# A change to a kernel

A Trainium2 kernel in Tile. Each change is traced through the code before it is run; then its result is given, and at the end why.

## The inputs

From the reference program:

~~~python
D_MODEL = 1024
BATCH = 1
SEQ = 256
DEPTH = 2
N_MIXERS = 4
EPS = 1e-6
Q_BLOCK = 128
CHUNK = 128
MLA_HEADS = 8
MLA_NOPE = 128
MLA_ROPE = 64
MLA_V = 128
MLA_Q_LORA = 384
MLA_KV_LORA = 256
ROPE_THETA = 10000.0
DIFF_HEADS = 8
DIFF_HD = D_MODEL // (2 * DIFF_HEADS)
MLSTM_HEADS = 8
MLSTM_QK = D_MODEL // 2 // MLSTM_HEADS
MLSTM_V = D_MODEL // MLSTM_HEADS
RET_HEADS = D_MODEL // 256
RET_QK = 256
RET_V = 2 * D_MODEL // RET_HEADS
FFN_HIDDEN = 2816
CONV_W = 3
DEPTH_2 = 1
HEAD_DIM = 64
MOBA_HEADS = 8
MOBA_BLOCK = 256
MOBA_TOPK = 3
DSA_HEADS = 8
DSA_MAX_TOPK = 256
IDX_HEADS = 8
IDX_DIM = 64
N_GROUPS = 4
EXPERTS_PER_GROUP = 8
N_EXPERTS = N_GROUPS * EXPERTS_PER_GROUP
EXPERT_TOPK = 2
EXPERT_FF = 512
DISPATCH_BLOCK = 256
Q_CHUNK = 128
RMS_EPS = 1e-6
NEG = -1e30
MOBA_WIDTH = MOBA_HEADS * HEAD_DIM
DSA_WIDTH = DSA_HEADS * HEAD_DIM
IDX_SCALE = (IDX_HEADS * IDX_DIM) ** -0.5
IN_COLS = sum(IN_SIZES)
SPLIT_POINTS = tuple(int(v) for v in np.cumsum(IN_SIZES)[:-1])
def setup_inputs(seed=0):
    out = dict(first_inputs(seed))
    for name, value in second_inputs(seed + 1).items():
        if name != "x":
            out[name + "_2"] = value
    return out
def setup_inputs(seed=0):
    import zlib
    import numpy as np
    out = dict(_drawn_inputs(seed))
    spreads = {}
    factors = {'ffn_conv_b': 3.262,
     'diff_subln_g': 3.859,
     'g_mix_2': 4.96,
     'g_ffn_2': 4.033,
     'b_group_2': 8.0,
     'b_expert_2': 8.0,
     'g_final_2': 2.836}
    for name, (base, spread) in spreads.items():
        noise = np.random.default_rng([zlib.crc32(name.encode()), seed]).standard_normal(out[name].shape)
        drawn = base * np.exp(spread * noise) if base else spread * noise
        out[name] = __import__('jax').numpy.asarray(drawn.astype(out[name].dtype))
    for name, factor in factors.items():
        out[name] = (out[name] * factor).astype(out[name].dtype)
    return out
~~~

## The kernel

This version passes the check below. Parts that the changes do not touch are left out, as marked.

~~~python
import itertools
import math
from contextlib import ExitStack, contextmanager
import numpy as np
import concourse.bass as bass
import concourse.tile as tile
from concourse import mybir
from concourse._compat import with_exitstack
FT = mybir.dt.float32
FR = mybir.dt.float32r
BF = mybir.dt.bfloat16
I32 = mybir.dt.int32
U32 = mybir.dt.uint32
AF = mybir.ActivationFunctionType
OP = mybir.AluOpType
AX = mybir.AxisListType
SB, KB = 4, 2
SLOTS = "eewww1ww023"
D = 1024
T = 256
# ... lines 21 to 24 left out
IDX_SCALE = 512 ** -0.5
# ... lines 26 to 47 left out
class Net:
# ... lines 49 to 65 left out
    def ps(self, shape=(512,)):
        return self.t(self.pp, (512,), FT, "ps", 8)
# ... lines 68 to 87 left out
    def wsplit(self, raw, n, *where, eng=None):
        hi, lo = self.pair(n, *where)
        v = lambda x: x
        if len(raw.shape) > 2:
            sh = raw.shape[1:]
            if len(sh) == 2:
                v = lambda x: x.rearrange("p (a b) -> p a b", a=sh[0])
            else:
                v = lambda x: x.rearrange("p (a b c) -> p a b c", a=sh[0], b=sh[1])
        self.nc.scalar.activation(v(hi), raw, AF.Copy)
        (eng or self.nc.vector).tensor_sub(v(lo), raw, v(hi).bitcast(FT))
        return hi, lo
    def mm3(self, out, a, b, start, stop):
        mm = self.nc.tensor.matmul
        mm(out, a[0], b[0], start=start, stop=False)
        mm(out, a[0], b[1], start=False, stop=False)
        mm(out, a[1], b[0], start=False, stop=stop)
    def bcast(self, pool, src, n=D, tag="gb"):
        t = self.t(pool, (n,), FT, tag, 1)
        self.nc.sync.dma_start(t, src.partition_broadcast(128))
        return t
    def newton(self, ssq, n):
        v = self.nc.vector
        x = self.small(n)
        v.tensor_scalar(x, ssq, 2.0 ** 26 / 128, EPS * 2.0 ** 26, op0=OP.mult, op1=OP.add)
        y = self.small(n)
        t = self.small(n)
        v.tensor_scalar(y.bitcast(I32), x.bitcast(I32), -0.5, float(0x5F3759DF - 2 ** 31), op0=OP.mult, op1=OP.add)
        for i in range(3):
# ... lines 117 to 121 left out
            v.scalar_tensor_tensor(y, t, -3.0 * (1, 4, 256)[i], y, op0=OP.add, op1=OP.mult)
        return y
    def rsqrt(self, ssq, n):
        v = self.nc.vector
        x, q, y, t = [self.small(n) for _ in range(4)]
        self.nc.scalar.activation(q, ssq, AF.Sqrt, scale=1.0 / 128, bias=self.eps)
        v.tensor_scalar(x, ssq, 1.0 / 128, EPS, op0=OP.mult, op1=OP.add)
# ... lines 129 to 131 left out
        v.tensor_scalar(t, t, -0.5, 1.5, op0=OP.mult, op1=OP.add)
        v.tensor_mul(y, y, t)
        return y
    def rstd_begin(self, s):
        self.nc.vector.tensor_scalar(s[:, 2:3], s[:, 0:1], EPS, None, op0=OP.add)
    def root(self, s):
        self.nc.scalar.activation(s[:, 4:5], s[:, 1:2], AF.Sqrt, bias=s[:, 2:3])
        self.nc.vector.tensor_scalar(s[:, 3:4], s[:, 1:2], s[:, 2:3], -0.5, op0=OP.add, op1=OP.mult)
    def rstd_end(self, s, rooted=False):
# ... lines 141 to 146 left out
        v.scalar_tensor_tensor(y, t, 1.5, y, op0=OP.add, op1=OP.mult)
        return y
    def square(self, p, s, i, j=None):
        j = self.t(self.dp, (512,), BF, "junk", 1) if j is None else j
        self.nc.scalar.activation(j, p, AF.Square, scale=1.0 / 32.0, accum_out=s[:, i:i + 1])
# ... lines 152 to 157 left out
    def settled(self):
        with ExitStack() as s:
            for x in self.after:
                s.enter_context(self.tc.issue_after(x))
            yield
    def evac(self, ps, hi, lo):
        a = self.nc.scalar.activation(hi, ps, AF.Copy)
        d = self.nc.vector.tensor_sub(lo, ps, hi.bitcast(FT))
        return a.ins, d.ins
    def transposed(self, y, n, hi, lo, b):
        for k0 in range(0, n, 4):
            m = min(4, n - k0)
            p = self.ps()
            for k in range(m):
                self.nc.tensor.transpose(p[:, k * 128:(k + 1) * 128], y[:, (k0 + k) * 128:(k0 + k + 1) * 128], self.ident)
            pv = p.rearrange("p (k t) -> p k t", k=4)[:, :m]
            sl = lambda x: x[:, k0:k0 + m, b * 128:(b + 1) * 128]
            x = self.evac(pv, sl(hi), sl(lo))
# ... lines 176 to 178 left out
    def gain(self, src, eng=None):
        self.gp = self.t(self.dp, (D,), FT, "gain", 1)
# ... lines 181 to 183 left out
    def gained(self, b, eng):
        w = [self.t(self.np, (512,), FT, f"nu{n}", 2) for n in range(2)]
        for n in range(2):
            if eng[n]:
                sl = slice(n * 512, (n + 1) * 512)
# ... lines 189 to 192 left out
    def diag(self, r):
        dg = self.t(self.np, (128,), FT, "dg", 2)
        self.nc.vector.tensor_scalar(dg, self.ident, r, None, op0=OP.mult)
        return dg
    def turned(self, w, dg):
        q = [self.ps().rearrange("p (k t) -> p k t", k=4) for _ in range(2)]
# ... lines 199 to 201 left out
    def spun(self, w, r):
        self.nc.vector.tensor_scalar(w[0], w[0], r, None, op0=OP.mult)
        self.nc.scalar.activation(w[1], w[1], AF.Copy, scale=r)
        q = [self.ps().rearrange("p (k t) -> p k t", k=4) for _ in range(2)]
        for k in range(8):
            self.nc.tensor.transpose(q[k // 4][:, k % 4], w[k // 4][:, k % 4 * 128:(k % 4 + 1) * 128], self.ident)
        return q
    def hi(self, q, xT, b, i):
        return self.nc.scalar.activation(xT[0][:, 4 * i:4 * i + 4, b * 128:(b + 1) * 128], q[i], AF.Copy)
    def lo(self, q, xT, b, i):
        sl = lambda x: x[:, 4 * i:4 * i + 4, b * 128:(b + 1) * 128]
        return self.nc.vector.tensor_sub(sl(xT[1]), q[i], sl(xT[0]).bitcast(FT))
    def both(self, q, xT, b):
        for i in range(2):
            a, d = self.hi(q, xT, b, i), self.lo(q, xT, b, i)
        self.after = [x.ins for x in (self.pool_ins, a, d)]
    def first(self, gnext):
        nc = self.nc
        xT = self.xt()
        with self.phase("np") as self.np, self.ordered():
            self.table(AF.Sqrt)
            s = [self.small(8) for _ in range(2)]
            w, dg = [], []
            for b in range(2):
                for i, p in enumerate(self.halves(self.h[:, b])):
# ... lines 227 to 235 left out
    def finish(self, accs, g, gnext, work, steady=True):
        nc, v, h = self.nc, self.nc.vector, self.h
        sl = [slice(0, 512), slice(512, 1024)]
# ... lines 239 to 244 left out
        with self.ordered():
            sa, sh, u = [[self.small(8) for _ in range(2)] for _ in range(2)] + [[[None, None], [None, None]]]
            def mul(b, n):
                u[b][n] = self.t(self.np, (512,), FT, f"nu{n}", 2)
                v.tensor_mul(u[b][n], accs[b][n], g[:, sl[n]])
            def add(b, r, n):
                v.scalar_tensor_tensor(h[:, b, sl[n]], u[b][n], r, h[:, b, sl[n]], op0=OP.mult, op1=OP.add)
# ... lines 252 to 258 left out
            for n in range(2):
                add(0, r3, n)
# ... lines 261 to 274 left out
            for i in range(2):
                self.hi(q0, xT, 0, i)
                early(xT, 0, i, 0)
                add(1, r2, i)
                self.square(h[:, 1, sl[i]], sh[1], i)
            w1 = self.gained(1, (nc.gpsimd, nc.gpsimd))
            for i in range(2):
                self.lo(q0, xT, 0, i)
# ... lines 283 to 290 left out
            for i in range(2):
                a = self.hi(q1, xT, 1, i)
                early(xT, 1, i, 0)
                d = self.lo(q1, xT, 1, i)
                early(xT, 1, i, 1)
            self.after = [x.ins for x in (self.pool_ins, a, d)]
        with self.settled():
# ... lines 298 to 303 left out
    def out_split(self, k, *where, eng=None):
        _, tiles, pieces, *_ = self.o
        pieces[k] = self.wsplit(tiles[k // 4][:, (k % 4) * D:(k % 4 + 1) * D], D, *where, eng=eng)
    def out_mm(self, ks, bs=(0, 1), ns=(0, 1)):
        aT, _, pieces, accs, done = self.o
        ks = list(ks)
        if not accs:
            accs.extend(self.acc() for _ in range(2))
        for b in bs:
            for n in ns:
                for k in ks:
                    a = [x[:, k, b * 128:(b + 1) * 128] for x in aT]
                    self.mm3(accs[b][n], a, [x[:, n * 512:(n + 1) * 512] for x in pieces[k]], k == 0, k == 7)
# ... lines 317 to 339 left out
    def setup(self):
# ... lines 341 to 344 left out
        keep = lambda shape, tag, dt=FT: self.t(self.cp, shape, dt, tag, 1)
# ... lines 346 to 348 left out
        self.h = self.t(self.hp, (2, D), FT, "h", 1)
# ... lines 350 to 352 left out
        c = self.t(self.cp, (C_PM,), FT, "consts", 1)
        nc.sync.dma_start(c, self.ins["consts"][:, :C_PM])
        nc.sync.dma_start(self.h[:, 1], xv[:, 1])
        self.dense, self.perm = self.t(self.dp, (C_N - C_COS,), FT, "dense", 1), self.t(self.dp, (128,), FR, "perm", 1)
        self.ranks = self.t(self.dp, (2, 128), BF, "ranks", 1)
        self.ident, self.io = c[:, C_ID:C_ID + 128], c[:, C_IO:C_IO + 128]
# ... lines 359 to 362 left out
    def pipe(n, *stages, drain=()):
        state = {}
        for t in range(n + len(stages) - 1):
            if 0 <= t - n < len(drain):
                drain[t - n]()
            for lag, stage in enumerate(stages):
                if 0 <= t - lag < n:
                    state[t - lag] = stage(t - lag, state.get(t - lag))
    def late_consts(self):
        raw = self.t(self.lp, (3, 128), FT, "raw", 1)
        for t, at, n in ((raw.rearrange("p a b -> p (a b)"), C_PM, 384), (self.dense, C_COS, C_N - C_COS)):
            self.nc.sync.dma_start(t, self.ins["consts"][:, at:at + n])
        self.nc.gpsimd.tensor_copy(self.perm, raw[:, 0])
# ... lines 376 to 388 stand in the diff
        self.nc.gpsimd.memset(z, 0.0)
        for j in range(2):
            r = slice(64 * (1 - j), 64 * (1 - j) + 64)
            for x in out[j]:
                self.nc.gpsimd.tensor_copy(x[r], z[r])
        return out
    def rope_split(self, ps, out):
        v = self.nc.vector
        u = self.A((T,), "ru")
        def put(w):
            v.tensor_add(u, u, w)
            for j, (hi, lo) in enumerate(out):
                r = slice(64 * j, 64 * j + 64) if len(out) > 1 else slice(0, 128)
                self.nc.scalar.activation(hi[r], u[r], AF.Copy)
                v.tensor_sub(lo[r], u[r], hi[r].bitcast(FT))
        return self.rope_from(ps, u, True, put)
# ... lines 405 to 411 stand in the diff
        nc.gpsimd.tensor_mul(u, u, self.cos)
        def finish():
            p2 = self.ps()[:, :T]
            for i in range(2):
                nc.tensor.matmul(p2, self.perm, q[i], start=i == 0, stop=i == 1)
            w = self.A((T,), "rw", bufs=1)
# ... lines 418 to 427 stand in the diff
    def mla_begin(self):
        nc = self.nc
        w = lambda n: self.ins[n][0]
        t = [self.t(self.wp, (4096,), FT, "w", self.NW) for _ in range(2)]
        self.lat_w, self.lat = t, {}
        for j in range(4):
            for t, name, n in zip(self.lat_w, ("mla_w_dq", "mla_w_dkv"), (384, 320)):
                nc.sync.dma_start(t[:, 2 * j * n:2 * (j + 1) * n].rearrange("p (k n) -> p k n", k=2), w(name)[j * 256:(j + 1) * 256].rearrange("(k p) n -> p k n", p=128))
        self.gl = self.bcast(self.lp, w("mla_q_norm_g"), 384, "gq"), self.bcast(self.lp, w("mla_kv_norm_g"), 256, "gk")
        tu, _ = self.wload(w("mla_w_ukv").rearrange("(k p) n -> p k n", p=128), (2, 2048))
# ... lines 438 to 440 left out
    def mla_split(self, j, *where):
        out = []
        for i, n in ((0, 768), (1, 640)):
            raw = self.lat_w[i][:, j * n:(j + 1) * n]
            hi, lo = where[i] if len(where) > i else self.pair(n)
            self.nc.scalar.activation(hi, raw, AF.Copy)
            self.nc.vector.tensor_sub(lo, raw, hi.bitcast(FT))
            out.append((hi, lo))
        self.lat[j] = out
    def mla(self, xT):
        nc, ins, A = self.nc, self.ins, self.A
# ... lines 452 to 456 left out
        with self.phase("mla") as self.ap:
# ... lines 458 to 460 left out
            accs = [self.acc() for _ in range(2)]
            def latent(b, js):
                for j in js:
                    for kk in range(2):
                        k = 2 * j + kk
                        a = [x[:, k, b * 128:(b + 1) * 128] for x in xT]
                        for i, n in ((0, 384), (1, 320)):
                            self.mm3(accs[b][i][:, :n], a, [x[:, kk * n:(kk + 1) * n] for x in self.lat[j][i]], k == 0, k == 7)
# ... lines 469 to 478 left out
            def kv_split(q, k, eng=None):
                kvp[q, k] = self.wsplit(tu[:, k * 2048 + q * 1024:k * 2048 + (q + 1) * 1024], 1024, eng=eng)
# ... lines 481 to 486 left out
            def normed(b):
                v = nc.vector
                aq, ak = accs[b]
                s, x, q, y1, t = [self.small(2) for _ in range(5)]
                y = ys[:, b]
                nc.scalar.activation(y[:, 384:640], ak[:, :256], AF.Square, accum_out=s[:, 1:2], scale=math.sqrt(384 / 256))
                nc.scalar.activation(y[:, :384], aq[:, :384], AF.Square, accum_out=s[:, 0:1])
                nc.scalar.activation(q, s, AF.Sqrt, scale=1.0 / 384.0, bias=self.eps)
                v.tensor_scalar(x, s, 1.0 / 384.0, EPS, op0=OP.mult, op1=OP.add)
# ... lines 496 to 498 left out
                v.scalar_tensor_tensor(y1, t, -3.0, y1, op0=OP.add, op1=OP.mult)
                v.scalar_tensor_tensor(y[:, 384:640], ak[:, :256], y1[:, 1:2], gk, op0=OP.mult, op1=OP.mult)
                v.scalar_tensor_tensor(y[:, :384], aq[:, :384], y1[:, 0:1], gq, op0=OP.mult, op1=OP.mult)
                for z in range(2):
                    nc.scalar.activation(y[:, 640 + 64 * z:704 + 64 * z], ak[:, 256:320], AF.Copy)
                return y
            def turned(b, y):
                self.transposed(y[:, 384:640], 2, ck[0], ck[1], b)
                nc.tensor.transpose(pkr[:, b * 128:(b + 1) * 128], y[:, 640:768], self.ident)
                return self.transposed(y, 3, cq[0], cq[1], b)
            def value(q, b):
                p = self.ps()
                for k in range(2):
                    wv = [x.rearrange("p (h c) -> p h c", h=4)[:, :, 128:] for x in kvp[q, k]]
                    self.mm3(p.rearrange("p (h c) -> p h c", h=4), [x[:, k, b * 128:(b + 1) * 128] for x in ck], wv, k == 0, k == 1)
# ... lines 514 to 520 left out
            with self.settled():
# ... lines 522 to 526 left out
            for q in range(2):
# ... lines 528 to 532 left out
                for hh in range(4):
                    p = self.ps()
                    for k in range(2):
                        self.mm3(p[:, :T], [x[:, hh * 256:hh * 256 + 128] for x in kvp[q, k]], [x[:, k, :] for x in ck], k == 0, k == 1)
                    self.evac(p[:, :T], *[x[:, 4 * q + hh] for x in kn])
                self.evac(value(q, 1), *[x[:, 1, q * 512:(q + 1) * 512] for x in v])
            scale = 192 ** -0.5
            oT = self.xt()
            cur = {}
            def project(hd, _):
                q, pr, jj = hd // 4, hd // 2 % 2, hd % 2
                tv = tq[q][:, :2304].rearrange("p (k h c) -> p k h c", k=3, h=4)
                if jj == 0:
                    with self.settled():
                        wr = self.wsplit(tv[:, :, 2 * pr:2 * pr + 2, 128:], 384, self.ap, "r", 1)
                        cur["nope"] = self.wsplit(tv[:, :, 2 * pr:2 * pr + 2, :128], 768)
                    qr = self.pair(T, self.ap, "qr", 2)
                    p = self.ps()[:, :T]
                    for k in range(3):
                        self.mm3(p, [x[:, k * 128:(k + 1) * 128] for x in wr], [x[:, k, :] for x in cq], k == 0, k == 2)
                    cur["qr"] = qr
                    rope = self.rope_split(p, [qr])
                p = self.ps()[:, :T]
                for k in range(3):
                    self.mm3(p, [x[:, k * 256 + jj * 128:k * 256 + (jj + 1) * 128] for x in cur["nope"]], [x[:, k, :] for x in cq], k == 0, k == 2)
                qn = self.pair(T, self.ap, "qn", 2)
                self.evac(p, *qn)
                if jj == 0:
                    rope()
                return qn, cur["qr"]
            def scores(hd, st):
                qn, qr = st
                sc = self.ps().rearrange("p (b k) -> p b k", b=2)
                for b in range(2):
                    bs = slice(b * 128, (b + 1) * 128)
                    self.mm3(sc[:, b], [x[:, bs] for x in qn], [x[:, hd] for x in kn], True, False)
                    self.mm3(sc[:, b], [x[:, bs] for x in qr], kr[hd % 2], False, True)
                mx = self.small(2)
                nc.vector.reduce_max(mx, sc, axis=AX.X)
                nc.vector.tensor_scalar(mx, mx, -scale, None, op0=OP.mult)
                pb = A((2, T), "P", bufs=2)
                sm = self.small(2)
                for b in range(2):
                    nc.scalar.activation(pb[:, b], sc[:, b], AF.Exp, scale=scale, bias=mx[:, b:b + 1], accum_out=sm[:, b:b + 1])
# ... lines 577 to 582 left out
            def values(hd, pT):
                po = self.ps()[:, :T]
                for kb in range(2):
                    self.mm3(po, [x[:, kb, hd * 128:(hd + 1) * 128] for x in v], [x[:, kb] for x in pT], kb == 0, kb == 1)
                self.evac(po, oT[0][:, hd], oT[1][:, hd])
            step = lambda k: lambda: self.out_step(k)
            self.out_begin(oT, w("mla_w_o"))
            self.pipe(8, project, scores, lambda hd, pb: self.att_T(pb, True), values, drain=(step(0), step(1), step(2)))
        return self.proj_out(self.to_ffn(ins["norm_g"][0, 1], ins["norm_g"][1, 0]))
    def split_tiles(self, n, tag, bufs=1):
        return [self.A((n,), tag + x, FR, bufs) for x in ("", "l")]
    def att_T(self, pr, split=False):
        pt = self.ps().rearrange("p (k q) -> p k q", k=2)
        for b in range(2):
            for kb in range(2):
                self.nc.tensor.transpose(pt[:, kb, b * 128:(b + 1) * 128], pr[b][:, kb * 128:(kb + 1) * 128], self.ident)
# ... lines 599 to 603 left out
        self.nc.scalar.activation(pT, pt, AF.Copy)
        return pT
    def bproj(self, out, w, xT, sl=slice(0, T), ks=range(8)):
        for k in ks:
            self.mm3(out[:, sl], [x[:, k * 128:(k + 1) * 128] for x in w], [x[:, k, sl] for x in xT], k == 0, k == 7)
    def aproj_part(self, p, pc, xT, b, ks):
        for k in ks:
            a = [x[:, k, b * 128:(b + 1) * 128] for x in xT]
            self.mm3(p[b], a, [x[:, (k % 2) * 512:(k % 2 + 1) * 512] for x in pc[k // 2]], k == 0, k == 7)
    def aproj_head(self, t, n=3):
        with self.settled():
            pc = [self.wsplit(t[0][:, j * 1024:(j + 1) * 1024], 1024) for j in range(n)]
        def early(xT, b, i, lo):
            self.begun = self.begun or (self.acc(), pc)
            for k in range(4 * i, min(4 * i + 4, 2 * n)):
                for j in range(2 - lo):
                    w = pc[k // 2][j][:, (k % 2) * 512:(k % 2 + 1) * 512]
                    self.nc.tensor.matmul(self.begun[0][b], xT[lo][:, k, b * 128:(b + 1) * 128], w, start=k + j + lo == 0, stop=False)
        return [t], early
    def aproj(self, tw, xT, out):
        split = lambda j: self.wsplit(tw[:, j * 1024:(j + 1) * 1024], 1024)
# ... lines 625 to 629 left out
        for j in range(len(pc), 4):
            with self.settled():
# ... lines 632 to 636 left out
    def chunk(self, tw, n, c):
        return self.wsplit(tw[:, :8 * n].rearrange("p (k n) -> p k n", k=8)[:, :, c * 128:(c + 1) * 128], 1024)
# ... lines 639 to 645 left out
    def diff(self, xT):
        nc, ins, A = self.nc, self.ins, self.A
        wq = ins["diff_w_qkv"][0].rearrange("(k p) n -> p k n", p=128)
        scale = 0.125
        with self.phase("lag") as lag:
            end = self.to_ffn(ins["norm_g"][1, 1], ins["g_mix_2"][0], lag)
            self.diff_heads(xT, wq, scale, lag)
            return self.proj_out(end, 5)
    def diff_heads(self, xT, wq, scale, lag):
        nc, ins, A = self.nc, self.ins, self.A
        with self.phase("diff") as self.ap:
# ... lines 657 to 659 left out
            with self.settled():
                nc.vector.tensor_scalar(sg, sg, 1.0 - LAM_INIT, None, op0=OP.mult)
                l2 = self.small(2)
                lq = lp.rearrange("p (a b) d -> p a b d", b=2)
                nc.vector.tensor_mul(lq[:, :, 0], lq[:, :, 0], lq[:, :, 1])
                nc.vector.reduce_sum(l2, lq[:, :, 0], axis=AX.X)
                nc.scalar.activation(l2, l2, AF.Exp)
                nc.vector.scalar_tensor_tensor(nlam, l2[:, 1:2], -LAM_INIT, l2[:, 0:1], op0=OP.add, op1=OP.subtract)
            v = A((2, D), "v")
            for n in range(2):
# ... lines 670 to 676 stand in the diff
                    cur["k"] = self.wload(wq[:, :, 1024 + q * 512:1024 + (q + 1) * 512], (8, 512))[0]
# ... lines 678 to 687 stand in the diff
                nc.scalar.activation(qq, p, AF.Copy)
                bias = A((2, T), "bias", bufs=2)
                with self.settled():
                    nc.gpsimd.tensor_scalar(bias, self.const(C_DIST, 512).rearrange("p (b k) -> p b k", b=2), -(2.0 ** -(hd + 1)) / scale, None, op0=OP.mult)
                return qq, kp, bias
# ... lines 693 to 706 stand in the diff
                    pa.append((s, sm, rc))
                self.positive = pa[1][1][:, 0:1]
                return pa
            def differ(pa):
                for s, sm, rc in pa:
                    nc.vector.reciprocal(rc, sm)
                    nc.vector.tensor_scalar(rc[:, 1:2], rc[:, 1:2], nlam, None, op0=OP.mult)
                    nc.vector.tensor_scalar(s[:, 0], s[:, 0], rc[:, 0:1], None, op0=OP.mult)
                    nc.vector.scalar_tensor_tensor(s[:, 0], s[:, 1], rc[:, 1:2], s[:, 0], op0=OP.mult, op1=OP.add)
                return [x[0][:, 0] for x in pa]
            group = {hd: (g, n) for g, n in ((0, 3), (3, 3), (6, 2)) for hd in range(g, g + n)}
            def values(hd, pT):
                g, n = group[hd]
                if hd == g:
# ... lines 721 to 723 left out
                for b in range(2):
                    for kb in range(2):
                        nc.tensor.matmul(po[:, b], pT[:, kb, b * 128:(b + 1) * 128], v[:, kb, hd * 128:(hd + 1) * 128], start=kb == 0, stop=kb == 1)
                nc.scalar.activation(o[:, :, hd - g], po, AF.Copy)
                for b in range(2):
                    j = self.t(self.dp, (512,), BF, "junk", 1)
                    i = b * n + hd - g
                    nc.scalar.activation(j[:, :128], o[:, b, hd - g], AF.Square, accum_out=s8[:, i:i + 1])
# ... lines 732 to 737 left out
            def put(p, at):
                hi, lo = [at(x) for x in oT]
                a = nc.scalar.activation(hi, p, AF.Copy, scale=sg)
                d = nc.vector.scalar_tensor_tensor(lo, p, sg, hi.bitcast(FT), op0=OP.mult, op1=OP.subtract)
                return a.ins, d.ins
            def turn(g):
# ... lines 744 to 746 left out
                for b in range(2):
                    p = self.ps()
                    for hh in range(n):
                        nc.tensor.transpose(p[:, hh * 128:(hh + 1) * 128], o[:, b, hh], self.ident)
                    self.after = put(p[:, :n * 128].rearrange("p (h t) -> p h t", h=n), lambda x: x[:, g:g + n, b * 128:(b + 1) * 128])
# ... lines 752 to 785 left out
                values(7, pT[7])
                turn(3)
                normed(6)
                mm(2)
                turn(6)
                self.out_mm((3, 4, 5, 6, 7), (0,))
    def masked_scores(self, q, kp, mask):
        nc, A = self.nc, self.A
        scale = 0.125
# ... lines 795 to 804 stand in the diff
            ss.append(s)
        nc.vector.tensor_scalar(mx, mx, -scale, None, op0=OP.mult)
        for j in range(2):
            for b in range(2):
                i = 2 * j + b
                nc.scalar.activation(ss[j][:, seg[b]], ss[j][:, seg[b]], AF.Exp, scale=scale, bias=mx[:, i:i + 1], accum_out=sm[:, i:i + 1])
        nc.vector.reciprocal(rc, sm)
        for j in range(2):
            for b in range(2):
                i = 2 * j + b
                nc.vector.tensor_scalar(ss[j][:, seg[b]], ss[j][:, seg[b]], rc[:, i:i + 1], None, op0=OP.mult)
        return ss
    def masked_T(self, ss):
        out = []
        for s in ss:
            pt = self.ps()
            for i in range(3):
                self.nc.tensor.transpose(pt[:, i * 128:(i + 1) * 128], s[:, i * 128:(i + 1) * 128], self.ident)
            pT = self.A((384,), "hpT", bufs=3)
            self.nc.scalar.activation(pT, pt[:, :384], AF.Copy)
            out.append(pT)
        return out
    def masked_values(self, pTs, v, pr, oT):
        po = self.ps()
        for j in range(2):
            cs = slice((2 * pr + j) * 64, (2 * pr + j + 1) * 64)
            r = slice(64 * j, 64 * j + 64)
# ... lines 832 to 850 left out
    def hyb_heads(self, xT, oTs):
        nc, A, load = self.nc, self.A, self.hyb_load
        wi = self.ins["w_in_2"][0].rearrange("(k p) n -> p k n", p=128)
        with self.phase("hatt") as self.ap:
            def qhead(tw, m, later=False):
                t = A((T,), "hq", bufs=6)
                p = self.ps()[:, :T]
                self.bproj(p, self.chunk(tw, 512, m), xT)
                return t, self.rope_from(p, t, later)
            def khead(tw, m, later=False):
                p = self.ps()[:, :T]
                self.bproj(p, self.chunk(tw, 512, m), xT)
# ... lines 863 to 869 stand in the diff
                vs.append(v)
            value_proj(1024)
            tw = load(3072, 512)
            def proj_idx(m):
                t, fin = qhead(tw, m, True)
                qi.append(t)
                return fin
            late = []
            for m in range(4):
                late.append(proj_idx(m))
                if m:
# ... lines 881 to 907 stand in the diff
            def index(b, sums):
                nk = 128 * (b + 1)
# ... lines 910 to 925 stand in the diff
                            nc.vector.scalar_tensor_tensor(ac, rz, wiv[:, b, hd:hd + 1], ac, op0=OP.mult, op1=OP.add)
                nc.vector.tensor_add(ac, ac, cs)
                def select(r):
                    if r < 8:
                        m8 = self.small(8)
                        nc.vector.max(m8, ac)
                        nc.vector.match_replace(ac, m8, ac, -3.0e38)
                        return
                    nc.vector.tensor_scalar(ac, ac, -1.0e38, None, op0=OP.is_lt)
                    nc.vector.tensor_scalar(ac, ac, -NEG, NEG, op0=OP.mult, op1=OP.add)
# ... lines 936 to 938 left out
            def project(i, _):
# ... lines 940 to 945 left out
                kp, f1 = khead(tws[z][0], pr, True)
# ... lines 947 to 959 left out
                return q, kp
# ... lines 961 to 976 left out
    def gates_load(self, half):
        nc, w = self.nc, lambda n: self.ins[n + "_2"][0]
        self.tg = [self.hyb_load(3656 + z * 1024 + half * 512, 512) for z in range(2)]
        tpp = self.t(self.wp, (4096,), FT, "w", self.NW)
        self.tp = [tpp[:, z * 2048:(z + 1) * 2048] for z in range(2)]
        for z, n in enumerate(("w_proj_a", "w_proj_b")):
            nc.sync.dma_start(self.tp[z].rearrange("p (k n) -> p k n", k=4), w(n)[:, half * 512:(half + 1) * 512].rearrange("(k p) n -> p k n", p=128))
    def hyb_gates(self, xT, oTs, mixT):
        nc, A = self.nc, self.A
        with self.phase("hout") as self.ap:
            for half in range(2):
                if half:
                    self.gates_load(half)
# ... lines 990 to 996 left out
                for m in range(4):
# ... lines 998 to 1003 left out
                    for z in range(2):
                        pc = self.wsplit(tp[z].rearrange("p (k n) -> p k n", k=4)[:, :, m * 128:(m + 1) * 128], 512)
                        for k in range(4):
                            self.mm3(pp[:, z], [x[:, k * 128:(k + 1) * 128] for x in pc], [x[:, k, :] for x in oTs[z]], k == 0, k == 3)
                    nc.vector.tensor_mul(sg, sg, pp)
                    nc.gpsimd.tensor_add(sg[:, 0], sg[:, 0], sg[:, 1])
                    self.evac(sg[:, 0], mixT[0][:, half * 4 + m], mixT[1][:, half * 4 + m])
    def router_load(self, pool):
        nc = self.nc
        w = lambda n: self.ins[n + "_2"][0]
        wr, br = self.router = self.t(pool, (8, 36), FT, "wr", 1), self.t(pool, (36,), FT, "br", 1)
# ... lines 1015 to 1020 left out
    def to_moe(self):
        nc, v, h = self.nc, self.nc.vector, self.h
        N = lambda shape, tag, dt=FT, bufs=1: self.t(self.np, shape, dt, tag, bufs)
# ... lines 1024 to 1028 left out
        v.tensor_scalar(rev, io[:, 0:4], -1.0, 5.0, op0=OP.mult, op1=OP.add)
        asg, one, ex = N((2, 32), "asg", BF), N((2, 2, 32), "one", BF), N((2, 32), "ex")
        cm, m8 = self.small(2), [self.small(8) for _ in range(2)]
        gm = self.gm = self.small(2, "gm", bufs=1)
        self.p1 = self.small(2, "p1", bufs=1)
        sel, sn = [self.small(8).rearrange("p (b g) -> p b g", b=2) for _ in range(2)]
        i8, f8 = N((2, 8), "i8", U32), self.small(4)
        def choose(b, lp, r):
            lg, g1, c1 = self.lg[:, b], gm[:, b:b + 1], cm[:, b:b + 1]
            yield v.scalar_tensor_tensor(lg, lp[:, b * 36:(b + 1) * 36], r, br, op0=OP.mult, op1=OP.add)
# ... lines 1039 to 1045 left out
            yield v.tensor_scalar(f8[:, 2 * b:2 * b + 2], i8[:, b, 0:2], 1.0, None, op0=OP.add)
# ... lines 1047 to 1049 left out
        def go(accs, work):
# ... lines 1051 to 1056 left out
            def turned(b, n):
                yT[b, n] = N((4, 128), "yT", bufs=3)
                p = self.ps()
                for k in range(4):
                    nc.tensor.transpose(p[:, k * 128:(k + 1) * 128], ys[b][:, (4 * n + k) * 128:(4 * n + k + 1) * 128], self.ident)
                nc.scalar.activation(yT[b, n], p.rearrange("p (k t) -> p k t", k=4), AF.Copy)
# ... lines 1063 to 1065 left out
            ss = [self.small(8) for _ in range(2)]
            def half(b, n):
                sl = slice(n * 512, (n + 1) * 512)
                yield v.tensor_add(h[:, b, sl], h[:, b, sl], accs[b][n])
                self.square(h[:, b, sl], ss[b], n)
                yield (nc.gpsimd, v)[n].tensor_mul(ys[b][:, sl], h[:, b, sl], self.gp[:, sl])
            self.accs = accs
            def kept(b):
                for n in range(2):
                    nc.tensor.matmul(accs[b][n], self.ident, h[:, b, n * 512:(n + 1) * 512], start=True, stop=False)
            def scale(b):
                yield self.rstd_begin(ss[b])
                yield rs.append(self.rstd_end(ss[b]))
            def place(b):
                yk = ys[b].rearrange("q (p k) -> q k p", k=8)
                hi, lo = self.xs[0][:, b], self.xs[1][:, b]
                nc.scalar.activation(hi, yk, AF.Copy, scale=rs[b])
                if b:
                    nc.scalar.activation(ys[b], ys[b], AF.Copy, scale=rs[b])
                else:
                    nc.gpsimd.tensor_scalar(ys[b], ys[b], rs[b], None, op0=OP.mult)
                nc.gpsimd.tensor_sub(lo, yk, hi.bitcast(FT))
            def run(*gs):
                for _ in itertools.zip_longest(*gs):
# ... lines 1090 to 1092 left out
            with self.ordered():
                run(half(0, 0))
                run(half(0, 1))
                run(scale(0))
                for n in range(2):
                    turned(0, n)
                run(half(1, 0))
# ... lines 1100 to 1108 left out
                run(half(1, 1))
                for _ in range(5):
                    next(c0)
                run(scale(1), c0)
# ... lines 1113 to 1124 left out
                v.scalar_tensor_tensor(self.rank, rp[:, 0:64].rearrange("p (b e) -> p b e", b=2), 1.0, asg, op0=OP.add, op1=OP.mult)
# ... lines 1126 to 1129 left out
    def gates(self, tmp):
# ... lines 1131 to 1137 left out
        v.tensor_scalar(dn, p1, 1.0, None, op0=OP.add)
# ... lines 1139 to 1145 left out
    def spill(self, key):
# ... lines 1147 to 1154 left out
        v.scalar_tensor_tensor(it[:, 0], it[:, 1], -32.0, m8, op0=OP.mult, op1=OP.add)
        v.tensor_scalar(it[:, 1], it[:, 1], 128.0, 64.0, op0=OP.mult, op1=OP.add)
# ... lines 1157 to 1159 left out
        v.tensor_scalar(f8, it[:, 0], -1.0, 0.0, op0=OP.add, op1=OP.max)
        v.tensor_copy(self.ei, f8)
    def wtile(self):
        where = SLOTS[self.wi % len(SLOTS)]
        self.wi += 1
        pool, tag, bufs = {"e": (self.mw0, "mw", 2), "w": (self.wp, "w", self.NW)}.get(where) or (self.mwa[int(where)], "mw", 1)
        return self.t(pool, (4096,), FT, tag, bufs)
    def wslot(self, name, p, x):
# ... lines 1168 to 1175 left out
        elif p < 15:
# ... lines 1177 to 1188 left out
    def turn(self, hid, hT, pt):
        for c in range(4):
            self.nc.tensor.transpose(pt[:, c * 128:(c + 1) * 128], hid[:, c], self.ident)
        self.nc.scalar.activation(hT.rearrange("p c s -> p (c s)"), pt, AF.Copy)
        return hT
    def weights(self):
        self.fetch(2 - len(self.ahead))
        return [self.ahead.pop(0) for _ in range(2)]
    def fetch(self, n):
        for _ in range(n):
# ... lines 1199 to 1209 left out
    def pairs(self, ps):
        nc, v, io, accs = self.nc, self.nc.vector, self.io, self.accs
        mm = nc.tensor.matmul
        A = lambda shape, tag, dt=FT, bufs=1: self.t(self.ep, shape, dt, tag, bufs)
# ... lines 1214 to 1268 left out
        before = None
# ... lines 1270 to 1304 left out
    def overflow(self):
        nc, tc = self.nc, self.tc
        n = nc.values_load(self.ni[0:1, 0:1], min_val=0, max_val=7)
        A = lambda shape, tag, dt=FT, bufs=1: self.t(self.ep, shape, dt, tag, bufs)
        own = A((2, 4, 64), "oh", FR), A((2, 4, 64), "og"), A((8, 256), "xg"), A((4, 128), "hid"), A((4, 128), "hT")
        wt, ps = [self.wtile() for _ in range(3)], [self.ps() for _ in range(4)]
# ... lines 1311 to 1375 left out
    def final(self, accs):
# ... lines 1377 to 1379 left out
        def half(b, n):
            self.square(accs[b][n], s[b], n, self.junk)
            if n == 0:
                v.tensor_mul(y[:, b, n], accs[b][n], self.gp[:, :512])
        def put(b, r):
# ... lines 1385 to 1412 left out
    def ffn(self, i, xT, gnext):
        nc, ins, A = self.nc, self.ins, self.A
        wd = ins["ffn_w_down"][i].rearrange("(m p) n -> p m n", p=128)
        accs = [self.acc() for _ in range(2)]
        with self.phase("ffn") as self.ap, self.phase("ffnn") as self.np:
# ... lines 1418 to 1438 left out
            for m0 in range(0, 22, 4):
                ng = min(4, 22 - m0)
                (tg, _), (tv, _) = self.up_load(i, m0)
                td, _ = self.wload(wd[:, m0:m0 + ng, :], (ng, D))
# ... lines 1443 to 1528 left out
~~~

## The check

Each version is built for the chip and then run in the instruction-level simulator with its race detector on. The run must end, and the outputs must be finite and agree with the reference within bounds. A version can fail by a data race, a semaphore race, a deadlock, NaN or inf, wrong values, a read of memory that it has not written, or a refusal by the build. The simulator fills memory that was never written with NaN and refuses most reads of bytes that still belong to an earlier tile. Tile gives a tile its slot at its first write; tiles of one tag take their slots in the order in which the code first writes them, while other ready work may be reordered; a deadlock over slots is found when the kernel is built.

## Change 1, to the kernel above

~~~diff
--- before.py
+++ after.py
@@ -376,13 +376,6 @@
         self.nc.gpsimd.tensor_copy(self.ranks, raw[:, 1:3])
     def A(self, shape, tag, dt=FT, bufs=1):
         return self.t(self.ap, shape, dt, tag, bufs)
-    def padded(self, tag, bufs):
-        out = [self.A((T,), f"{tag}{j}", bufs=bufs) for j in range(2)]
-        with self.settled():
-            for j in range(2):
-                r = slice(64 * (1 - j), 64 * (1 - j) + 64)
-                self.nc.gpsimd.memset(out[j][r], 0.0)
-        return out
     def zeroed(self, tag):
         z = self.A((T,), "rw")
         out = [self.pair(T, self.ap, f"{tag}{j}", 1) for j in range(2)]
@@ -405,7 +398,7 @@
     def rope_from(self, ps, out, later=False, put=None):
         nc = self.nc
         q = self.pair(T, self.ap, "rq", 2)
-        u = self.A((T,), "ru") if isinstance(out, list) else out
+        u = self.A((T,), "ru") if put else out
         nc.scalar.activation(q[0], ps, AF.Copy)
         nc.scalar.activation(u, ps, AF.Copy)
         nc.gpsimd.tensor_sub(q[1], u, q[0].bitcast(FT))
@@ -418,10 +411,6 @@
             nc.vector.tensor_mul(w, p2, self.sin)
             if put:
                 put(w)
-            elif isinstance(out, list):
-                for j in range(2):
-                    r = slice(64 * j, 64 * j + 64)
-                    nc.gpsimd.tensor_add(out[j][r], u[r], w[r])
             else:
                 nc.gpsimd.tensor_add(out, u, w)
         return finish if later else finish()
@@ -670,7 +659,6 @@
                 tw, _ = self.wload(wq[:, :, 2048 + n * 512:2048 + (n + 1) * 512], (8, 512))
                 self.aproj(tw, xT, lambda b: v[:, b, n * 512:(n + 1) * 512])
             oT, cur = [], {}
-            kps = [self.padded(f"kp{i}", 1) for i in range(KB)]
             def project(hd, _):
                 q, hh = hd // 4, hd % 4
                 if hh == 0:
@@ -678,10 +666,8 @@
                     cur["q"] = self.wload(wq[:, :, q * 512:(q + 1) * 512], (8, 512))[0]
                 p = self.ps()[:, :T]
                 self.bproj(p, self.chunk(cur["k"], 512, hh), xT)
-                kp = kps[hd % KB]
-                for j in range(2):
-                    r = slice(64 * j, 64 * j + 64)
-                    nc.scalar.activation(kp[j][r], p[r], AF.Copy)
+                kp = A((T,), "kp", bufs=KB)
+                nc.scalar.activation(kp, p, AF.Copy)
                 p = self.ps()[:, :T]
                 self.bproj(p, self.chunk(cur["q"], 512, hh), xT)
                 qq = A((T,), "dq", bufs=KB)
@@ -693,14 +679,17 @@
             def weigh(hd, st):
                 qq, kp, bias = st
                 pa = []
+                sc2 = [self.ps().rearrange("p (b k) -> p b k", b=2) for _ in range(2)]
                 for b in range(2):
-                    sc = self.ps().rearrange("p (j k) -> p j k", j=2)
                     for j in range(2):
-                        nc.tensor.matmul(sc[:, j], qq[:, b * 128:(b + 1) * 128], kp[j], start=True, stop=True)
+                        r = slice(64 * j, 64 * j + 64)
+                        nc.tensor.matmul(sc2[j][:, b], qq[r, b * 128:(b + 1) * 128], kp[r], start=True, stop=True)
+                for b in range(2):
+                    sc = [x[:, b] for x in sc2]
                     s = A((2, T), "s", bufs=SB)
                     mx, sm, rc = self.small(2), self.small(2), self.small(2)
                     for j in range(2):
-                        nc.vector.tensor_tensor_reduce(out=s[:, j], in0=sc[:, j], in1=bias[:, b], scale=1.0, scalar=-3e38, op0=OP.add, op1=OP.max, accum_out=mx[:, j:j + 1])
+                        nc.vector.tensor_tensor_reduce(out=s[:, j], in0=sc[j], in1=bias[:, b], scale=1.0, scalar=-3e38, op0=OP.add, op1=OP.max, accum_out=mx[:, j:j + 1])
                     nc.vector.tensor_scalar(mx, mx, -scale, None, op0=OP.mult)
                     for j in range(2):
                         nc.scalar.activation(s[:, j], s[:, j], AF.Exp, scale=scale, bias=mx[:, j:j + 1], accum_out=sm[:, j:j + 1])
@@ -795,10 +784,13 @@
         seg = (slice(0, 128), slice(128, 384))
         mx, sm, rc = self.small(4), self.small(4), self.small(4)
         ss = []
+        half = lambda x, j: x[64 * j:64 * j + 64]
+        scs = [self.ps() for _ in range(2)]
+        for b in range(2):
+            for j in range(2):
+                nc.tensor.matmul(scs[j][:, seg[b]], half(q, j)[:, b * 128:(b + 1) * 128], half(kp, j)[:, :128 * (b + 1)], start=True, stop=True)
         for j in range(2):
-            sc = self.ps()
-            nc.tensor.matmul(sc[:, 0:128], q[:, 0:128], kp[j][:, 0:128], start=True, stop=True)
-            nc.tensor.matmul(sc[:, 128:384], q[:, 128:256], kp[j], start=True, stop=True)
+            sc = scs[j]
             s = A((384,), "hs", bufs=4)
             for b in range(2):
                 nc.vector.tensor_tensor_reduce(out=s[:, seg[b]], in0=sc[:, seg[b]], in1=mask[:, seg[b]], scale=1.0, scalar=-3e38, op0=OP.add, op1=OP.max, accum_out=mx[:, 2 * j + b:2 * j + b + 1])
@@ -863,7 +855,7 @@
                 kp = kps[m]
                 return kp, self.rope_from(p, kp, later)
             vs, tws, qi = [], [], []
-            kps = [self.padded(f"hk{i}", 1) for i in range(4)]
+            kps = [A((T,), f"hk{i}") for i in range(4)]
             def value_proj(c):
                 v = A((2, 512), "hv", bufs=2)
                 self.aproj(load(c, 512), xT, lambda b: v[:, b])
@@ -881,27 +873,26 @@
                     late.pop(0)()
             tw = self.wload(wi[:, :, 3584:3656], (8, 72))[1]
             hi, lo = self.pair(1024)
-            for z in range(2):
-                o = lambda x: x.rearrange("p (k n) -> p k n", k=8)[:, :, 64 * z:64 * z + 64]
-                nc.scalar.activation(o(hi), tw[:, :, 0:64], AF.Copy)
-                nc.vector.tensor_sub(o(lo), tw[:, :, 0:64], o(hi).bitcast(FT))
-            wh, wl = self.wsplit(tw[:, :, 64:72], 64)
+            cols = lambda x: x.rearrange("p (k n) -> p k n", k=8)
+            for a, b, c, d in ((0, 72, 0, 72), (72, 128, 8, 64)):
+                nc.scalar.activation(cols(hi)[:, :, a:b], tw[:, :, c:d], AF.Copy)
+                nc.vector.tensor_sub(cols(lo)[:, :, a:b], tw[:, :, c:d], cols(hi)[:, :, a:b].bitcast(FT))
             p = self.ps()[:, :T]
             self.bproj(p, (hi, lo), xT)
-            ki = self.padded("ki", 1)
-            rope = self.rope_from(p, ki, True)
+            wiT = A((T,), "iacc", bufs=2)
+            nc.scalar.activation(wiT[64:72], p[64:72], AF.Copy, scale=IDX_SCALE)
+            ki = A((T,), "ki")
+            kraw = A((T,), "iacc", bufs=2)
+            for z in range(2):
+                nc.scalar.activation(kraw[64 * z:64 * z + 64], p[0:64], AF.Copy)
+            rope = self.rope_from(kraw, ki, True)
             late.pop()()
-            p = self.ps()
-            for k in range(8):
-                self.mm3(p[:8, :T], [x[:, k * 8:(k + 1) * 8] for x in (wh, wl)], [x[:, k, :] for x in xT], k == 0, k == 7)
-            wiT = A((T,), "iacc", bufs=2)
-            nc.scalar.activation(wiT[:8], p[:8, :T], AF.Copy, scale=IDX_SCALE)
             rope()
             wiv = A((2, 8), "wiv")
             def index_weights():
                 p = self.ps()
                 for b in range(2):
-                    nc.tensor.transpose(p[:, b * 8:b * 8 + 8], wiT[:8, b * 128:(b + 1) * 128], self.ident[:8, :8])
+                    nc.tensor.transpose(p[:, b * 8:b * 8 + 8], wiT[64:72, b * 128:(b + 1) * 128], self.ident[64:72, 64:72])
                 nc.scalar.activation(wiv.rearrange("p b h -> p (b h)"), p[:, :16], AF.Copy)
             mask = A((384,), "dmask")
             cau = self.const(C_CAU, 384)
@@ -910,16 +901,19 @@
                 ms = mask[:, 0:128] if b == 0 else mask[:, 128:384]
                 cs = cau[:, 0:128] if b == 0 else cau[:, 128:384]
                 ac = A((T,), "iacc", bufs=2)[:, :nk]
-                for h0 in range(0, 8, 512 // nk):
-                    p = self.ps().rearrange("p (h k) -> p h k", k=nk)
-                    for z in range(512 // nk):
+                m = 512 // nk
+                for h0 in range(0, 8, 2 * m):
+                    rows = [slice(64 * j, 64 * j + 64) for j in range(2)]
+                    pj = [self.ps().rearrange("p (h k) -> p h k", k=nk) for _ in range(2)]
+                    for z in range(m):
+                        for j, r in enumerate(rows):
+                            nc.tensor.matmul(pj[j][:, z], qi[h0 // 2 + z][r, b * 128:(b + 1) * 128], ki[r, :nk], start=True, stop=True)
+                    rls = [A((512,), "irelu", bufs=2) for _ in range(2)]
+                    for rl, p in zip(rls, pj):
+                        nc.scalar.activation(rl, p.rearrange("p h k -> p (h k)"), AF.Relu)
+                    for z in range(2 * m):
                         hd = h0 + z
-                        nc.tensor.matmul(p[:, z], qi[hd // 2][:, b * 128:(b + 1) * 128], ki[hd % 2][:, :nk], start=True, stop=True)
-                    rl = A((512,), "irelu", bufs=2)
-                    nc.scalar.activation(rl, p.rearrange("p h k -> p (h k)"), AF.Relu)
-                    for z in range(512 // nk):
-                        hd = h0 + z
-                        rz = rl[:, z * nk:(z + 1) * nk]
+                        rz = rls[z % 2][:, z // 2 * nk:(z // 2 + 1) * nk]
                         if hd == 0:
                             nc.vector.tensor_scalar(ac, rz, wiv[:, b, hd:hd + 1], None, op0=OP.mult)
                         else:
~~~

### Trace

1. Hunks in order.
 - `padded` is removed.
 - `rope_from` now chooses `u` by `if put` instead of by `isinstance(out, list)`, and its list branch in `finish` goes. The tag touched is "ru" (bufs 1).
 - `diff_heads`: `kps` goes. `kp` becomes one [128, 256] tile of tag "kp", bufs KB = 2.
 - `weigh`: two PSUM tiles `sc2[j]`, with matmuls over 64 rows each.
 - `masked_scores`: `scs[j]`, likewise over 64-row halves.
 - `hyb_heads`: `kps` are four plain tiles "hk0".."hk3".
 - Index keys and weights: one projection of 128 columns. `wiT` lives on partitions 64:72, `kraw` takes tag "iacc", and `ki` is one tile.
 - `index`: `pj[j]` pairs, `rls` pairs of "irelu".

2. `padded`. Its printed callers were `kps` in `diff_heads`, `kps` in `hyb_heads` and `ki`, and all three are replaced. The zero halves are no longer read if every consumer contracts over 64 rows. Steps 5 to 8 check that.

3. `rope_from`, plain callers. `qhead` passes `t`, `khead` passes `kps[m]`, and the index key passes `ki`, all without `put`. Then `u = out`: `nc.scalar.activation(u, ps, AF.Copy)` writes it, `tensor_mul(u, u, self.cos)` updates it, and `tensor_add(out, u, w)` finishes it. The values are the same as the old list branch gave on both halves.

4. `rope_from`, the caller with `put`. The only one printed is `rope_split`, which the diff leaves alone. It does `u = self.A((T,), "ru")`, defines `put(w)` whose first line is `v.tensor_add(u, u, w)`, and returns `self.rope_from(ps, u, True, put)`. Which tile does `put` add to?
 - Before the change, `out` was a tile and not a list, so the inner `u` was `out`, the very tile that `put` closes over. The activation and the cosine product therefore landed in it.
 - After the change, `put` is a function and so true, and `u = self.A((T,), "ru") if put else out` makes a second tile. Call the tile of `rope_split` U0 and the new one U1.
 - `activation(u, ps)` writes U1, `gpsimd.tensor_sub(q[1], u, ...)` reads U1, and `gpsimd.tensor_mul(u, u, self.cos)` updates U1. `out`, which is U0, is not mentioned again, because `finish` goes `if put: put(w)`.
 - `put(w)` then runs `tensor_add(U0, U0, w)`. No instruction has written U0, and its first write is this same instruction, which also takes it as an input.
 - Both tiles share tag "ru" with one slot. U1 is written first and gets it. U0 takes the slot at the add, after U1's last access, the multiply on GpSimd. The bytes physically there are U1's, but they were never written as U0.
 - The add is thus a read of a tile without a write, on every schedule.
 - Is it reached? In `mla`, `project(0, _)` has `jj == 0`, calls `rope = self.rope_split(p, [qr])` and later `rope()`. This is the first mixer's path, for heads 0, 2, 4 and 6. Whether the key's rope in the unseen `mla` lines also goes this way is not printed, and it is not needed.

5. `weigh`. Do two row tiles share a bank? For b=0 the writes go to `sc2[0][:, 0]` from rows 0:64 and `sc2[1][:, 0]` from rows 64:128. For b=1 they go to column block 1 of the same two tiles. Each bank sees only one row tile, which meets the rule that the Trainium skill gives in "PSUM — Partial Sum Buffer" against different row tiles in one bank. Each matmul has `start=True, stop=True`, so the second clear loses no partial sum. The vector read of `sc2[0][:, 0]` follows all four matmuls in code, and same-bank tracking orders it. `qq[r, ...]` and `kp[r]` start at the same partition, 0 or 64.

6. `kp` with bufs=2. `nc.scalar.activation(kp, p, AF.Copy)` writes all 128 rows. The tile for hd=2 reuses hd=0's slot after the `weigh(0)` matmuls, which come earlier in the printed flow, so this closes, though the calling lines are left out.

7. `masked_scores`. For j=0, b=1 the output is `scs[0][:, 128:384]`, 256 columns, from `half(q,0)[:, 128:256]` and `half(kp,0)[:, :256]`. For j=1 the same goes to `scs[1]`. The widths match, and there is one row tile per bank.

8. Index projection. The column pairs are (0:72 from 0:72) and (72:128 from 8:64), which is 72 + 56 = 128 columns for each k, so `hi` and `lo` are full. Rows 0:64 of `p` are the keys, rows 64:72 are the head weights, and the rest is filler that nobody reads. `wiT[64:72]` is written from `p[64:72]`. Its transpose uses `self.ident[64:72, 64:72]`, an 8x8 identity on the same start partition. `kraw` gets both halves from `p[0:64]`, so all 128 rows are written before `rope_from` reads them. The copy to partition 64 from partition 0 has quadrant-aligned starts; the Trainium skill does not state a rule on input against output starts for ScalarE.

9. Tag "iacc", two slots: `wiT`, `kraw`, then `ac` for b=0 and b=1. Can `ac` wait for ever? `kraw` is released after the two activations in `rope_from`. `wiT` is released after the transposes of `index_weights`, which must precede any `ac` write in any case because that write reads `wiv`. No cycle appears.

10. `index`. For b=0, nk=128 and m=4, with one trip covering heads 0..7. For b=1, nk=256 and m=2, with h0=0 and 4. At h0=4, z=1, j=1 the matmul takes `qi[3]` rows 64:128, head 7, into `pj[1][:, 1]`. The reader at z=3 uses `rls[1][:, 256:512]` with hd=7. They agree. "irelu" needs two slots and has two. Each PSUM pair is 2 of 8 banks.

11. Weighing. The row-tiled scores, the packed index projection and the slot reuse all hold on the printed lines. The fault is step 4: the condition `if put` is inverted for the one caller that owns its tile, so `v.tensor_add(u, u, w)` reads a "ru" tile that nothing wrote. It occurs in the first mixer, ahead of all the other changed code, and does not depend on timing. NaN or wrong queries could only follow from that read, so the forecast is a read of unwritten memory or of bytes that are another tile's.

Verdict before the run: it reads memory that it has not written, or goes out of bounds (chance of passing: 3 in 100).

### Result

The version read memory that it had not written, or went out of bounds.

~~~text
RuntimeError: Attempt to read data for sbuf tensor ru_93_433 (id: 84) accessed memory that's potentially conflicting with
  - ru_96_436 (line 65, id: 87)
~~~

## Trying a fix

Step 4 of the trace found this fault. In the message, ru_93_433 (id 84) is the tile that `rope_split` creates and `put` reads, U0 there; ru_96_436 (id 87) is the later tile of `rope_from`, U1, which held the slot before it. Letting `rope_from` use `out` again supplies one shared tile.

~~~diff
--- before.py
+++ after.py
@@ -399,5 +399,5 @@
         nc = self.nc
         q = self.pair(T, self.ap, "rq", 2)
-        u = self.A((T,), "ru") if put else out
+        u = out
         nc.scalar.activation(q[0], ps, AF.Copy)
         nc.scalar.activation(u, ps, AF.Copy)
~~~

With `u = out`, the copy and the cosine product write the tile that `put` closes over, as before the change, and no second "ru" tile exists. Plain callers already took `out`. No tile is added, so space does not grow. The remaining risk lies in the later changed code, which the first fault stopped from running: the row-tiled matmuls and the copies from rows 0:64 to 64:128. Chance of passing: 85 in 100.

The patched version passed the check.

The run confirms that sharing one "ru" tile clears the refused read and that the other hunks, carried along unchanged and not tested alone, pass with it; the patched version was not run on a chip. The patch cures the fault and gives up no part of the change's aim: `padded` and the list branch stay removed. The same tile choice could instead be mended by having `rope_from` pass its tile to `put`, so that `put` adds to the tile that `rope_from` fills.

## Why change 1 failed

The deciding rule comes from the check's text: a tile gets its slot at its first write, and most reads of bytes that still belong to an earlier tile are refused. Before the change the test was `isinstance(out, list)`. The caller with `put` passes a tile, so the test was false and `u` was `out`; the copy and the product by `self.cos` thus landed in the tile that `put` adds to.

On a chip (not run), both tiles take the tag's single slot, so the add could find the intended cosine product there, once Tile's slot release has ordered it after the multiply. The code shows the same bytes.

The trace in hindsight. The trace's forecast was right. Step 4 decided it: it followed `out` through `rope_from` and found that `put` adds to a tile with no earlier write. Step 11 says "the condition `if put` is inverted for the one caller that owns its tile"; that is false as to callers, since `qhead`, `khead` and the index key also pass tiles of their own. `rope_split` is the only printed one that passes `put`. Step 2 says that steps 5 to 8 check that every consumer contracts over 64 rows; the consumer of `ki` is in `index`, which only step 10 reads. Steps 6 and 9 leaned partly on left-out lines or the flow around them; step 4 rests on printed lines. In the simulator, the first result settles the "ru" read only; the build had passed, so it had found no deadlock over slots. The patched version carries the other hunks unchanged, so together they pass the simulator, which settles nothing about the chip.

To carry over. When a change swaps the test that picks a helper's working tile, check for each caller whether its callback still refers to the tile that the helper writes; if the helper fills a second tile instead, whatever its tag, the callback reads a tile that the helper did not write.
